# A change to a kernel

A Trainium2 kernel in raw Bass. Each change is traced through the code before it is run; then its result is given, and at the end why.

## The inputs

From the reference program:

~~~python
D_MODEL = 1024
BATCH = 1
SEQ = 256
DEPTH = 2
CHUNK = 64
EPS = 1e-6
N_A = DEPTH // 2
N_B = DEPTH - N_A
A_CHUNK = 128
A_DFF = 2 * D_MODEL
A_GROUPS = 8
A_GROUP_DIM = A_DFF // A_GROUPS
B_HEADS = 16
B_HEAD_DIM = D_MODEL // B_HEADS
N_LEFT_CHUNKS = 8
BAND = (N_LEFT_CHUNKS + 1) * CHUNK
MAX_REL = 256
ATTN_SCALE = B_HEAD_DIM ** -0.5
NEG_INF = -1e30
FFN_HIDDEN = -(-8 * D_MODEL // (3 * 256)) * 256
DEPTH_2 = 1
MEM_LEN = 256
HEAD_DIM = 64
NSA_HEADS = 8
NSA_KV_HEADS = 2
NSA_GROUP = NSA_HEADS // NSA_KV_HEADS
SB_HEADS = 8
MIX_WIDTH = (NSA_HEADS + SB_HEADS) * HEAD_DIM
CMP_LEN = 32
CMP_STRIDE = 16
CMP_HIDDEN = 256
SEL_BLOCK = 64
SEL_TOPK = 16
WINDOW = 512
Q_BLOCK = 128
ROT_DIM = HEAD_DIM // 4
ROPE_THETA = 500000.0
MEM_HEADS = 4
D_FF = 2816
NORM_EPS = 1e-6
NEG = -1e30
FORCE_SCORE = 1e4
KV_W = NSA_KV_HEADS * HEAD_DIM
IN_COLS = sum(IN_SPLITS)
_drawn_inputs = setup_inputs
def setup_inputs(seed=0):
    out = dict(first_inputs(seed))
    for name, value in second_inputs(seed + 1).items():
        if name != "x":
            out[name + "_2"] = value
    return out
def setup_inputs(seed=0):
    import zlib
    import numpy as np
    out = dict(_drawn_inputs(seed))
    spreads = {}
    factors = {'a_sgu_norm': 5.47,
     'kv_norm': 8.0,
     'b_norm': 8.0,
     'b_rel_bias': 5.303,
     'ffn_norm': 2.988,
     'nsa_q_norm_2': 8.0,
     'nsa_kc_norm_2': 8.0,
     'nsa_ks_norm_2': 8.0,
     'nsa_kw_norm_2': 8.0,
     'cmp_pos_k_2': 8.0,
     'cmp_pos_v_2': 3.128,
     'mem_x_norm_2': 8.0,
     'mem_kv_norm_2': 8.0,
     'mem_q_norm_2': 8.0,
     'mem_k_norm_2': 8.0,
     'ffn2_norm_2': 3.257}
    for name, (base, spread) in spreads.items():
        noise = np.random.default_rng([zlib.crc32(name.encode()), seed]).standard_normal(out[name].shape)
        drawn = base * np.exp(spread * noise) if base else spread * noise
        out[name] = __import__('jax').numpy.asarray(drawn.astype(out[name].dtype))
    for name, factor in factors.items():
        out[name] = (out[name] * factor).astype(out[name].dtype)
    return out
~~~

## The kernel

This version passes the check below. Parts that the changes do not touch are left out, as marked.

~~~python
from contextlib import ExitStack
import numpy as np
import concourse.bass as bass
from concourse import mybir
P = 128
F32 = mybir.dt.float32
F32R = mybir.dt.float32r
I32 = mybir.dt.int32
ALU = mybir.AluOpType
ACT = mybir.ActivationFunctionType
AX_X = mybir.AxisListType.X
TOK = 256
TT = TOK // P
D = 1024
KD = D // P
HEAD = 64
SCALE = HEAD ** -0.5
# ... lines 18 to 22 left out
FFN_BLK = 256
# ... lines 24 to 35 left out
RAW = 3
BLK = 512
(G_A, G_FFN0, G_KV, G_B, G_FFN1, G_MEMKV, G_FINAL, G_FFN2, G_MIX, G_MEMX, G_FFN3) = range(11)
GAINS = [("a_norm", 0), ("ffn_norm", 0), ("kv_norm", 0), ("b_norm", 0), ("ffn_norm", D), ("mem_kv_norm_2", 0),
# ... lines 40 to 45 stand in the diff
Z_Q, Z_KC, Z_VC, Z_KS, Z_VS, Z_KW, Z_VW, Z_G, Z_SQ, Z_SK, Z_SV = (
    0, 512, 640, 768, 896, 1024, 1152, 1280, 1304, 1816, 2328)
Z_HELD = Z_SQ + BLK
AT_SV = Z_SQ
# ... lines 50 to 56 left out
def build(nc, ins, out):
# ... lines 58 to 62 left out
        for c0 in list(range(start, n_cols, BLK)) + list(range(0, start, BLK)):
# ... lines 64 to 89 left out
    for c0 in (D, D + BLK):
# ... lines 91 to 93 left out
    for c0 in range(0, D, 256):
# ... lines 95 to 100 left out
    for c0, n in ((BLK, BLK), (0, BLK), (2 * BLK, Z_SQ - 2 * BLK)):
# ... lines 102 to 105 left out
    for c0 in (Z_SQ, Z_SK):
# ... lines 107 to 111 left out
    for c0 in (Z_SQ + 256, Z_SK + 256):
# ... lines 113 to 119 left out
    U_MOUT = len(units)
    for k0 in (4, 6, 0, 2):
        units.append((2, D, [(0, part(ins["w_out_2"], k0 * P, 2, 0, D))]))
    U_MQ = narrow(ins["mem_wq_2"])
# ... lines 124 to 140 left out
    def splits(k):
        m_at[0] += k
        return banks(k), m_at[0] - k
# ... lines 144 to 164 left out
        before = len([x for x in ACT_FREED if x < n])
# ... lines 166 to 197 left out
    C_O = blocks(2)
# ... lines 199 to 208 left out
    C_MKV = blocks(1)
# ... lines 210 to 228 left out
    N_CO = banks(2)
    T_ON.append(splits(1))
    N_P2.append(banks(2))
    N_MKT = banks(1)
# ... lines 233 to 246 stand in the diff
    T_FFN3.append(splits(2))
    C_MEMO = blocks(2)
    F.append(ffn_numbers(tr=T_FFN3))
    ACT_FREED += [n + g for n in N_S2 + N_S3 for g in range(2)]
    with ExitStack() as ctx:
        def sb(name, shape, dt=F32, where=ctx):
            return where.enter_context(nc.sbuf_tensor(name, shape, dt))
        def sem(name):
            return ctx.enter_context(nc.semaphore(name))
        acc = [ctx.enter_context(nc.psum_tensor(f"acc{i}", [P, BLK], F32)) for i in range(4)]
        tb = [ctx.enter_context(nc.psum_tensor(f"turn{i}", [P, BLK], F32)) for i in range(4)]
# ... lines 258 to 263 left out
        with ExitStack() as s:
            mqk = sb("mqk", [P, TT, 8, HEAD], where=s)
            mval = sb("mval", [P, TT, 256], where=s)
            msq = sb("msq", [P, TT, 8, HEAD], where=s)
            mqt = sb("mqt", [P, 4, TOK], where=s)
            mss = sb("mss", [P, 16], where=s)
            mrs = sb("mrs", [P, 16], where=s)
        sb("under_xt1", [P, 2 * KD * TOK])
        X = sb("X", [P, TT, D])
        xn = sb("xn", [P, TT, D])
        ident = sb("ident", [P, P])
        gain_rows = sb("gain_rows", [P, 2, D])
        ahead = sb("ahead", [P, P])
        upto = sb("upto", [P, P])
        after = sb("after", [P, P])
# ... lines 279 to 284 left out
        rstd = sb("rstd", [P, 16, 2])
        tiny = sb("tiny", [P, 1])
        mgain = sb("mgain", [P, 2, HEAD])
# ... lines 288 to 295 left out
        with ExitStack() as s:
            ht = sb("ht", [P, 2, FFN_KT, TOK], F32R, where=s)
            sg = sb("sg", [P, 2, TT, FFN_BLK], where=s)
            hh = sb("hh", [P, 2, TT, FFN_BLK], where=s)
# ... lines 300 to 310 left out
        with ExitStack() as s:
# ... lines 312 to 344 left out
            with ExitStack() as s2:
# ... lines 346 to 349 left out
        with ExitStack() as s:
            sc3 = sb("sc3", [P, 2, 2, BLK], where=s)
            pt3 = sb("pt3", [P, 2, 2, BLK], where=s)
            mx3 = sb("mx3", [P, 4, 4], where=s)
# ... lines 354 to 359 stand in the diff
        sc2 = work[:, 0:2048].rearrange("p (b e n) -> p b e n", b=2, e=2)
        on = work[:, 2048:3072].rearrange("p (t n) -> p t n", t=TT)
        cmp_s, cmp_st = xn[:, 1, 0:256], xn[:, 1, 256:512]
        s_loaded = [sem(f"loaded{i}") for i in range(RAW)]
# ... lines 364 to 368 left out
        s_used = sem("weights_used")
        s_half = sem("first_tile_summed")
        s_row = sem("x_first_tile")
        s_gain = [sem(f"gain_loaded{i}") for i in range(2)]
        s_read = sem("acc_read")
        s_turned = sem("bank_filled")
# ... lines 375 to 377 left out
        s_rstd = sem("rstd_ready")
        s_xn = sem("normed")
        s_silu = sem("silu_done")
# ... lines 381 to 383 left out
        s_max = sem("score_max")
# ... lines 385 to 388 left out
        s_xs = sem("x_scaled")
# ... lines 390 to 397 left out
        s_hsq = sem("head_squares")
        s_hrs = sem("head_rstd")
# ... lines 400 to 411 left out
        s_sbpv = sem("stick_pv")
        s_sbhi = sem("stick_high")
        s_sbo = sem("stick_low")
# ... lines 415 to 421 stand in the diff
        def xt_hl(buf):
            return lambda hl, k: xt[buf][:, hl, k, :]
        def uvt(hl, k):
# ... lines 425 to 436 left out
        def spread(ap, dims):
            return bass.AP(ap.tensor, ap.offset, [list(ap.ap[0])] + dims)
# ... lines 439 to 442 left out
        def _(sp):
            for t in range(TT):
                sp.dma_start(X[:, t, :], ins["x"][0, t * P:(t + 1) * P, :]).then_inc(s_x[t], 16)
# ... lines 446 to 452 left out
            for t in range(TT):
                if t == 0:
                    sp.wait_ge(s_row, 8)
                else:
                    sp.wait_ge(s_read, F[3]["cd"] + 2)
                sp.dma_start(out[0, t * P:(t + 1) * P, :], X[:, t, :]).then_inc(s_out, 16)
            sp.wait_ge(s_out, 16 * TT)
        @block.gpsimd
        def _(pool):
            chain = [0]
            def link(i):
                chain[0] += 1
                i.then_inc(s_pch, 1)
                pool.wait_ge(s_pch, chain[0])
            def across(src, n):
                return bass.AP(src.tensor, src.offset, [[0, P], [1, n]])
            def load_gain(g):
                if g >= 2:
                    used = g - 2
                    if used == G_FINAL:
                        pool.wait_ge(s_xs, 2)
                    else:
                        pool.wait_ge(s_xn, 2 * norms_at(used) + 2)
                name, first = GAINS[g]
                src = bass.AP(ins[name].tensor, first, [[0, P], [1, D]])
                pool.dma_start(gain_rows[:, g % 2, :], src).then_inc(s_gain[g % 2], 16)
# ... lines 479 to 491 left out
            def rsqrt_of(dst, src, n, width, ready, value, done):
                pool.wait_ge(ready, value)
                link(nc.gpsimd.tensor_scalar(src, src, 1.0 / width, EPS, ALU.mult, ALU.add))
                nc.gpsimd.tensor_tensor(dst, src, halfpow[0:src.shape[0], 0:n], ALU.pow).then_inc(done, 1)
# ... lines 496 to 530 left out
            pool.wait_ge(s_used, 2)
# ... lines 532 to 541 left out
            pool.wait_ge(s_read, F[0]["cd"] + 2)
# ... lines 543 to 552 left out
            pool.dma_start(xn[:], ins["mem_2"][0].rearrange("(t p) d -> p t d", p=P)).then_inc(s_meml, 16)
            for i, name in enumerate(("mem_q_norm_2", "mem_k_norm_2")):
                pool.dma_start(mgain[:, i], across(ins[name], HEAD)).then_inc(s_meml, 16)
# ... lines 556 to 562 left out
            pool.wait_ge(s_read, F[2]["cd"] + 2)
# ... lines 564 to 583 left out
        def _(act):
            done = [0]
            def split_to(n):
                for u in range(done[0], min(n, N_UNITS)):
                    kt, w, _ = units[u]
                    act.wait_ge(s_loaded[u % RAW], arrived[u])
                    if u >= RING:
                        act.wait_ge(s_used, u - RING + 1)
                    nc.scalar.activation(w_hi[:, u % RING, 0:kt * w], raw[:, u % RAW, 0:kt * w],
                                         ACT.Copy).then_inc(s_hi, 1)
                done[0] = max(done[0], n)
            def squares(r, t, src, ready, value, plain=None):
                act.wait_ge(ready, value)
                at = SQUARES.index((r, t))
                if at:
                    act.wait_ge(s_stat, at)
                nc.scalar.activation(xn[:, t, :] if plain is None else plain, src[:, t, :], ACT.Square,
                                     accum_out=ss[:, r, t:t + 1]).then_inc(s_stat, 1)
            def high(n, dst):
                act.wait_ge(s_turned, n + 1)
                src = tb[n % 4][:]
                if len(dst.shape) == 3:
                    src = src.rearrange("p (k n) -> p k n", k=dst.shape[1])
                nc.scalar.activation(dst, src, ACT.Copy).then_inc(s_thi, 1)
            def high_rows(tr, buf, t):
# ... lines 609 to 619 stand in the diff
                u0, c0, tr = U_FFN[f][0], F[f]["c"], F[f]["tr"]
                for b in range(FFN_NB):
# ... lines 622 to 630 stand in the diff
                    if F[f]["mem"] and b == MEM_AT - 2:
                        for t in range(TT):
                            squares(R_MEM, t, xn, s_meml, 48,
                                    xt[1][:, 1, 4 * t:4 * t + 4, :].rearrange("p k n -> p (k n)"))
                    if F[f]["mem"] and 0 <= b - MEM_AT < TT:
                        high_rows(T_MEM, 1, b - MEM_AT)
# ... lines 637 to 651 left out
            for b in range(8):
                act.wait_ge(s_used, U_WIN + 2 * b + 2)
# ... lines 654 to 656 left out
                last.then_inc(s_read, 1)
# ... lines 658 to 663 left out
            def read_values(b):
                act.wait_ge(s_used, U_V + 2 * b + 2)
# ... lines 666 to 668 left out
                last.then_inc(s_read, 1)
            def read_kq(i):
                act.wait_ge(s_used, U_KQ + i + 1)
                dst = (kt_, qt)[i % 2][:, 2 * (i // 2):2 * (i // 2) + 2, :].rearrange("p k n -> p (k n)")
                nc.scalar.activation(dst, acc[2 * (i % 2)][:], ACT.Copy).then_inc(s_kq, 1)
            def exps(i):
                g, t, js = STEPS1[i]
                nk = keys_of(t)
                for half in range(2):
                    act.wait_ge(s_max, 2 * i + half + 1)
# ... lines 679 to 705 left out
            read_kq(7)
            split_to(U_O + 4)
            exps(3)
            exps(4)
# ... lines 710 to 732 stand in the diff
            norm_stage(R_MIX, 4, F[2]["cd"], T_MIX2, U_MIN)
            def read_z(c, u_last, at, n):
                act.wait_ge(s_used, u_last + 1)
                for t in range(TT):
                    last = nc.scalar.activation(z[:, t, at:at + n], acc[2 * (c % 2) + t][:, 0:n], ACT.Copy)
                last.then_inc(s_read, 1)
            def read_sqk(b, i):
                act.wait_ge(s_used, U_SQK[b] + i + 1)
                dst = (sqt, skt)[i][:, 2 * b:2 * b + 2, :].rearrange("p k n -> p (k n)")
                nc.scalar.activation(dst, acc[2 * i][:], ACT.Copy).then_inc(s_kq, 1)
            def stick_logs(b):
                if b:
                    act.wait_ge(s_sbpv, b)
                for h in range(4):
                    n = N_SB[b] + h
                    act.wait_ge(s_turned, n + 1)
                    nc.scalar.activation(stick[:, h, :], tb[n % 4][:, 0:384], ACT.Softplus, scale=SCALE).then_inc(s_sp, 1)
            def stick_weights(b):
                for h in range(4):
                    act.wait_ge(s_tri, 4 * b + h + 1)
                    nc.scalar.activation(stick[:, h, :], tb[(N_SB[b] + h) % 4][:, 0:384], ACT.Exp,
                                         scale=SCALE).then_inc(s_afree, 1)
            def stick_high(b):
                act.wait_ge(s_used, U_SQK[1] + 2)
                act.wait_ge(s_sbpv, b + 1)
                nc.scalar.activation(pair(xt_hl(0), 0, 4 + 2 * b), acc[(3, 1)[b]][:], ACT.Copy).then_inc(s_sbhi, 1)
            def exps2(i):
                t, w, js = STEPS2[i]
                nk = keys_of(t)
                for g in range(2):
                    act.wait_ge(s_max, K_SW + 2 * i + g + 1)
                    for e, j in enumerate(js):
                        seg = slice(e * nk, (e + 1) * nk)
                        last = nc.scalar.activation(sc2[:, i % 2, g, seg], tb[(N_S2[i] + g) % 4][:, seg], ACT.Exp,
                                                    scale=SCALE, bias=nm2[:, 2 * i + g, e:e + 1],
                                                    accum_out=sum2[:, w, t, 4 * g + j:4 * g + j + 1])
                    last.then_inc(s_afree, 1)
            def exps3(t):
                for half in range(2):
                    act.wait_ge(s_max, K_MATT + 2 * t + half + 1)
# ... lines 773 to 788 stand in the diff
                nc.scalar.activation(xt[0][:, 0, 0:2, t * P:(t + 1) * P],
                                     tb[n % 4][:, 0:256].rearrange("p (k n) -> p k n", k=2), ACT.Copy).then_inc(s_thi, 1)
            split_to(U_MIN + 6)
            act.wait_ge(s_built, 3)
            nc.scalar.activation(ident_r[:], ident[:], ACT.Copy).then_inc(s_masks, 1)
            nc.scalar.activation(unseen_r[:], unseen[:], ACT.Copy).then_inc(s_masks, 1)
            nc.scalar.activation(ahead_r[:], ahead[:], ACT.Copy).then_inc(s_masks, 1)
# ... lines 796 to 803 left out
            act.wait_ge(s_read, C_MIN + 3)
# ... lines 805 to 809 left out
            nc.scalar.activation(cmp_hl[0][:], cmp_g, ACT.Copy).then_inc(s_chi, 1)
# ... lines 811 to 827 left out
            act.wait_ge(s_used, U_CMP + 4)
# ... lines 829 to 835 left out
            act.wait_ge(s_used, U_MKV + 2)
            for t in range(TT):
                src = acc[2 - 2 * t]
                nc.scalar.activation(mqk[:, t, 4:8, :], src[:, 0:256].rearrange("p (h d) -> p h d", d=HEAD),
                                     ACT.Copy)
                last = nc.scalar.activation(mval[:, t, :], src[:, 256:512], ACT.Copy)
            last.then_inc(s_read, 1)
            act.wait_ge(s_cmx, 1)
            nc.scalar.activation(cmp_s, cmp_s, ACT.Exp, scale=SCALE).then_inc(s_cexp, 1)
            split_to(U_MOUT + 4)
# ... lines 846 to 871 stand in the diff
        def _(dve):
            done = [0]
            chain = [0]
            V = nc.vector
            def link(i):
                chain[0] += 1
                i.then_inc(s_dch, 1)
                dve.wait_ge(s_dch, chain[0])
            def split_to(n):
                for u in range(done[0], min(n, N_UNITS)):
                    kt, w, _ = units[u]
                    dve.wait_ge(s_hi, u + 1)
                    V.tensor_tensor(w_lo[:, u % RING, 0:kt * w], raw[:, u % RAW, 0:kt * w],
                                    w_hi[:, u % RING, 0:kt * w].bitcast(F32), ALU.subtract).then_inc(s_lo, 1)
                done[0] = max(done[0], n)
# ... lines 887 to 894 left out
            def low_rows(tr, buf, t):
                for q in range(2):
                    low(tr[t][0] + q, tr[t][1] + q, xt_rows(buf, 1, t, q), xt_rows(buf, 0, t, q))
            def scaled(src, r, g, t, dst=None, done=None):
                dve.wait_ge(s_rstd, RSQRTS.index((r, t)) + 1)
                dve.wait_ge(s_gain[g % 2], 16 * (g // 2 + 1))
# ... lines 901 to 906 stand in the diff
                else:
                    dve.wait_ge(s_used, u_last + 1)
                for half in range(2):
                    xs = X[:, t, half * BLK:(half + 1) * BLK]
                    y = acc[2 * ((c + half) % 2) + t][:]
                    if factor is None:
                        last = V.tensor_tensor(xs, y, xs, ALU.add)
                    else:
                        last = V.scalar_tensor_tensor(xs, y, factor, xs, ALU.mult, ALU.add)
                    if t == 1:
                        last.then_inc(s_read, 1)
                    elif half == 1:
# ... lines 919 to 931 stand in the diff
                (u0, ud), c0 = U_FFN[f], F[f]["c"]
                tr = F[f]["tr"]
# ... lines 934 to 941 stand in the diff
                        low_pair(*tr[b - 1], ht_hl, 2 * (b - 1))
                    if F[f]["mem"] and b == MEM_AT - 1:
                        for t in range(TT):
                            scaled(xn, R_MEM, G_MEMKV, t)
                    if F[f]["mem"] and 0 <= b - MEM_AT < TT:
                        low_rows(T_MEM, 1, b - MEM_AT)
                low_pair(*tr[FFN_NB - 1], ht_hl, 2 * (FFN_NB - 1))
                split_to(ud + FFN_NB)
            def copy_bank(n, dst, cols=BLK):
                dve.wait_ge(s_turned, n + 1)
                V.tensor_copy(dst, tb[n % 4][:, 0:cols]).then_inc(s_tfree, 1)
# ... lines 953 to 959 left out
            def mix_steps(b):
                for pos in MIX_AT.get(b, ()):
                    what, gp, i = MIX_ORDER[pos]
                    n = N_MIX + pos
                    if what == "mix":
                        dve.wait_ge(s_turned, n + 1)
                        V.tensor_tensor(mixed[:], tb[n % 4][:], sgu_gain[:, gp * BLK:(gp + 1) * BLK],
                                        ALU.mult).then_inc(s_tfree, 1)
# ... lines 968 to 976 left out
            for b in range(8):
                dve.wait_ge(s_read, C_WIN + b + 1)
# ... lines 979 to 983 left out
                if b == 3:
                    V.tensor_reduce(ss[:, 15, :], vss[:], AX_X, ALU.add).then_inc(s_vstat, 1)
                split_to(min(U_WIN + 2 * b + 6, U_WOUT + 2))
                if b == 4:
                    dve.wait_ge(s_built, 4)
                    dve.wait_ge(s_rstd, 3)
                    for t in range(TT):
                        V.tensor_scalar(w_spr[:, t], w_sp[:], rstd[:, 15, t:t + 1], None, ALU.mult).then_inc(s_spr, 1)
# ... lines 992 to 1001 left out
            def shift(i):
                g, t, js = STEPS1[i]
                nk, nh = keys_of(t), len(js)
                for half in range(2):
                    n = N_S1[i] + half
                    dve.wait_ge(s_turned, n + 1)
                    s3 = sc1[:, i % 2, half, :].rearrange("p (h k) -> p h k", h=nh)
                    V.scalar_tensor_tensor(s3, tb[n % 4][:].rearrange("p (h k) -> p h k", h=nh), SCALE,
                                           rel_bias(t, half, js, nk), ALU.mult, ALU.add).then_inc(s_tfree, 1)
                    dve.wait_ge(s_tfree, n + 1)
                    link(V.tensor_reduce(mx1[:, 2 * i + half, 0:nh], s3, AX_X, ALU.max))
                    V.tensor_scalar(nm1[:, 2 * i + half, 0:nh], mx1[:, 2 * i + half, 0:nh], -1.0, None,
                                    ALU.mult).then_inc(s_max, 1)
# ... lines 1015 to 1019 left out
            def heads_out(t, g):
# ... lines 1021 to 1024 left out
                V.tensor_tensor(xn[:, t, g * BLK:(g + 1) * BLK].rearrange("p (h d) -> p h d", d=HEAD),
                                acc[2 * t + 1][:].rearrange("p (h d) -> p h d", d=HEAD),
                                spread(rs, [[1, 8], [0, HEAD]]), ALU.mult).then_inc(s_o, 1)
# ... lines 1028 to 1051 left out
            heads_out(0, 1)
            shares(4)
            shift(5)
            low_out(0, 1)
# ... lines 1056 to 1082 stand in the diff
            dve.wait_ge(s_mixl, 16 * 11)
            link(V.tensor_copy(posf[:], posi[:]))
            link(V.tensor_tensor(ang[:], spread(posf[:], [[1, 3], [0, 8]]), spread(freq[:], [[0, 3], [1, 8]]), ALU.mult))
            for i in range(2):
                link(V.tensor_scalar(turns[:, i], ang[:], 1.0 / TWO_PI, 0.25 * i, ALU.mult, ALU.add))
            link(V.tensor_scalar(turns[:], turns[:], ROUND, None, ALU.add))
            link(V.tensor_scalar(turns[:], turns[:], -ROUND, None, ALU.add))
# ... lines 1090 to 1104 left out
            dve.wait_ge(s_read, C_MIN + 2)
            head_squares(parts[0:2])
            split_to(U_MIN + 8)
            dve.wait_ge(s_read, C_MIN + 3)
            head_squares(parts[2:3])
            for t in range(TT):
# ... lines 1111 to 1114 left out
                else:
                    r.then_inc(s_hsq, 1)
# ... lines 1117 to 1120 left out
            for i in range(2):
                for g in range(2):
                    V.tensor_tensor(cmp_g[:, i, :, 16 * g:16 * g + N_CMP],
                                    spread(cmp_a[:, i, g, :], [[1, 16], [8, N_CMP]]),
                                    spread(pe_t[:, i, :], [[1, 16], [0, N_CMP]]), ALU.add).then_inc(s_cg, 1)
            split_to(U_MIN + 10)
            dve.wait_ge(s_hrs, 1)
            dve.wait_ge(s_trig, 2)
            link(V.tensor_copy(trig[:, :, :, 1, :], trig[:, :, :, 0, :]))
            for t in range(TT):
                for i, (h0, nh, c0) in enumerate(parts):
                    heads = nr[:, t, h0:h0 + nh, :]
# ... lines 1133 to 1165 left out
            for i in range(2):
                dve.wait_ge(s_turned, N_HEADS + i + 1)
# ... lines 1168 to 1190 left out
            def compressed_heads():
                n = N_CKV
                dve.wait_ge(s_turned, n + 1)
                V.tensor_copy(kcn[:, 2, :], tb[n % 4][0:32, 0:HEAD]).then_inc(s_tfree, 1)
                dve.wait_ge(*freed(n))
                link(V.tensor_tensor(kcn[:, 0, :], kcn[:, 2, :], kcn[:, 2, :], ALU.mult))
                V.tensor_reduce(hss[0:32, 24:25], kcn[:, 0, :], AX_X, ALU.add).then_inc(s_hsq, 1)
                dve.wait_ge(s_turned, n + 2)
                V.tensor_tensor(vbd[:], spread(tb[(n + 1) % 4][:], [[0, 8], [1, HEAD]]),
                                spread(heads_of[:], [[1, 8], [0, HEAD]]), ALU.mult).then_inc(s_tfree, 1)
            def compressed_keys():
                dve.wait_ge(s_hrs, 2)
# ... lines 1203 to 1207 left out
            def compressed_scores():
                for g in range(2):
                    n = N_CS + g
                    dve.wait_ge(s_turned, n + 1)
                    V.tensor_tensor(shares[:, :, g],
                                    tb[n % 4][:, 0:P].rearrange("p (t j n) -> p t j n", t=2, j=4),
                                    spread(cmp_add[:], [[16, 2], [0, 4], [1, 16]]), ALU.add).then_inc(s_tfree, 1)
                dve.wait_ge(*freed(N_CS + 1))
                link(V.tensor_reduce(cmx[:], rows, AX_X, ALU.max))
                V.tensor_tensor(rows, rows, spread(cmx[:], [[1, 16], [0, 16]]), ALU.subtract).then_inc(s_cmx, 1)
            def compressed_shares():
                dve.wait_ge(s_cexp, 1)
                for g in range(2):
                    p4 = shares[:, :, g]
                    V.tensor_tensor(p4, p4, spread(cmp_keep[:], [[16, 2], [0, 4], [1, 16]]), ALU.mult).then_inc(s_cp, 1)
# ... lines 1223 to 1230 left out
            def compressed_out():
                for t in range(TT):
                    n = N_CO + t
                    dve.wait_ge(s_turned, n + 1)
                    V.tensor_tensor(heads3(on[:, t, :]), heads3(tb[n % 4][:]), per_head(wgt[:, 0, t, :]), ALU.mult
                                    ).then_inc(s_tfree, 1)
            def largest(n, nh, mx, nm):
                dve.wait_ge(s_turned, n + 1)
                link(V.tensor_reduce(mx, tb[n % 4][:].rearrange("p (h k) -> p h k", h=nh), AX_X, ALU.max))
                V.tensor_scalar(nm, mx, -SCALE, None, ALU.mult).then_inc(s_max, 1)
# ... lines 1241 to 1249 left out
            def part_out(w, t):
                last_step = 2 * t + (t + 1) * w + t
                link(V.reciprocal(rs2[:, w, t], sum2[:, w, t]))
                link(V.tensor_tensor(wgt[:, w + 1, t], spread(gate[:, t, w + 1:w + 2], [[3, 8]]), rs2[:, w, t], ALU.mult))
                dve.wait_ge(s_pv, K_SW + 2 * last_step + 2)
                V.tensor_tensor(heads3(xn[:, t, w * BLK:(w + 1) * BLK]), heads3(acc[1 + 2 * w][:]),
                                per_head(wgt[:, w + 1, t, :]), ALU.mult).then_inc(s_swr, 1)
            def sum_out(t):
                dve.wait_ge(*freed(N_CO + t))
                dve.wait_ge(s_swr, 2 * t + 2)
                link(V.tensor_tensor(on[:, t, :], on[:, t, :], xn[:, t, 0:BLK], ALU.add))
# ... lines 1261 to 1281 stand in the diff
                V.tensor_copy(mqt[:, 0:2, t * P:(t + 1) * P], tb[n % 4][:, 0:256].rearrange("p (k n) -> p k n", k=2)
# ... lines 1283 to 1289 stand in the diff
            def memory_out(t):
                link(V.reciprocal(rs3[:, t, :], sum3[:, t, :]))
                dve.wait_ge(s_pv, K_MATT + 2 * t + 2)
                V.tensor_tensor(xn[:, t, 0:256].rearrange("p (h d) -> p h d", d=HEAD),
                                acc[2 + t][:, 0:256].rearrange("p (h d) -> p h d", d=HEAD),
                                spread(rs3[:, t, :], [[1, 4], [0, HEAD]]), ALU.mult).then_inc(s_o, 1)
            def low_memo(t):
                n, m = T_MEMO[t]
                hi, lo = [xt[0][:, x, 0:2, t * P:(t + 1) * P] for x in range(2)]
                dve.wait_ge(s_thi, m + 1)
                V.tensor_tensor(lo, tb[n % 4][:, 0:256].rearrange("p (k n) -> p k n", k=2), hi.bitcast(F32),
                                ALU.subtract).then_inc(s_tfree, 1)
# ... lines 1302 to 1326 left out
            low_on(0)
            shares2(5)
            memory_keys()
            part_out(1, 1)
# ... lines 1331 to 1365 stand in the diff
                residual(7, F[3]["cd"], N_UNITS - 1, t, 0.5)
        @block.tensor
        def _(pe):
            mm = nc.tensor.matmul
            def take(n):
                if n >= 4:
                    pe.wait_ge(*freed(n - 4))
                return tb[n % 4]
            def turn(n, sources, before=None):
# ... lines 1375 to 1379 left out
                last.then_inc(s_turned, 1)
# ... lines 1381 to 1387 left out
            def by_columns_unit(u, c, src, k0, last_k):
                kt, n, _ = units[u]
                if k0 == 0 and c >= 2:
                    pe.wait_ge(s_read, c - 1)
# ... lines 1392 to 1397 left out
                last.then_inc(s_used, 1)
# ... lines 1399 to 1401 left out
            def by_columns_start(u0, c, src, tr, hooks={}):
                for t in range(TT):
                    tok = slice(t * P, (t + 1) * P)
                    pe.wait_ge(*freed(tr[t][0] + 1))
                    for i in range(4):
# ... lines 1407 to 1411 left out
                        elif k0 == 0 and b >= 2:
                            pe.wait_ge(s_read, b - 1)
# ... lines 1414 to 1416 left out
                        if t == 1:
                            last.then_inc(s_used, 1)
            def by_rows_all(u0, n_units, c, src, ready=None, second=None, tail=None, before_tile=None):
                def unit(i, tiles):
                    u = u0 + i
                    for half in range(2):
# ... lines 1423 to 1429 left out
                        if half == 0 and i == 0 and tiles[0] == 0:
                            pe.wait_ge(s_read, c)
                    return last
                n_tail = min(RING, n_units)
                pe.wait_ge(s_read, c - 1)
                for i in range(n_units - n_tail):
# ... lines 1436 to 1440 left out
                    unit(i, [0, 1]).then_inc(s_used, 1)
# ... lines 1442 to 1456 left out
            def turn_rows(tr, g, t, ready=None):
                pe.wait_ge(s_xn, 2 * norms_at(g) + t + 1)
                for q in range(2):
                    turn(tr[t][0] + q, [xn[:, t, k * P:(k + 1) * P] for k in range(4 * q, 4 * q + 4)])
# ... lines 1461 to 1755 left out
            def mixed_tile(t, half, nsa):
                for i in range(2 * nsa, 2 * nsa + 2):
                    u = U_MOUT + i
                    pe.wait_ge(s_lo, u + 1)
                    for k in range(2):
                        at = (4 + 2 * i + k) % KD
# ... lines 1762 to 1821 left out
            pe.wait_ge(s_read, C_MKV + 1)
# ... lines 1823 to 1836 left out
            def turn_mem(n, i, tiles, at):
                pe.wait_ge(s_mq, at)
                turn(n, [mqk[:, t, 4 * i + 2 * k:4 * i + 2 * k + 2, :] for k in range(2) for t in tiles])
            def memory_query(t):
                pe.wait_ge(s_lo, U_MQ + 1)
                pe.wait_ge(*freed(T_MX[t][0] + 1))
                if t == 0:
                    pe.wait_ge(s_row, 6)
                else:
                    pe.wait_ge(s_read, C_MO + 2)
                for k in range(KD):
                    last = product(acc[t][:, 0:256], [xt[0][:, hl, k, t * P:(t + 1) * P] for hl in range(2)],
                                   weights(U_MQ, k, 256), k == 0, k == KD - 1)
                last.then_inc(s_used if t else s_mqd, 1)
            def memory_scores(t):
                pe.wait_ge(*freed(N_MQT[t]))
                two = [take(N_S3[t] + half) for half in range(2)]
                for j in range(2):
                    for half in range(2):
                        rows = slice(HEAD * half, HEAD * half + HEAD)
                        last = mm(two[half][:, j * TOK:(j + 1) * TOK], mqt[rows, j, t * P:(t + 1) * P], mqt[rows, 2 + j, :],
                                  start=True, stop=True)
                        if j == 1:
                            last.then_inc(s_turned, 1)
            def memory_turn(t):
                for half in range(2):
                    pe.wait_ge(*freed(N_S3[t] + half))
                    turn(N_P3[t] + half, [sc3[:, t, half, e * P:(e + 1) * P] for e in range(4)])
            def memory_values(t):
                for half in range(2):
                    pe.wait_ge(*freed(N_P3[t] + half))
                    for j in range(2):
                        h = 2 * j + half
                        for kk in range(2):
                            last = mm(acc[2 + t][:, h * HEAD:(h + 1) * HEAD], pt3[:, t, half, j * TOK + kk * P:j * TOK + kk * P + P],
                                      mval[:, kk, h * HEAD:(h + 1) * HEAD], start=kk == 0, stop=kk == 1)
                    last.then_inc(s_pv, 1)
            def turn_memo(t):
                pe.wait_ge(s_o, 7 + t)
                turn(T_MEMO[t][0], [xn[:, t, k * P:(k + 1) * P] for k in range(2)])
# ... lines 1877 to 1884 stand in the diff
                                       weights(U_MEMO, k, D, half * BLK, BLK), k == 0, k == 1)
                last.then_inc(s_used if t else s_half, 1)
            pe.wait_ge(s_swr, 3)
            mixed_tile(1, 0, 0)
            turn_mem(N_MKT, 1, range(TT), 1)
            turn_on(1)
            mixed_tile(1, 1, 0)
            pe.wait_ge(*freed(T_ON[1][0]))
            turn_rows(T_MX, G_MEMX, 0)
# ... lines 1894 to 1908 stand in the diff
            turn_rows(T_FFN3, G_FFN3, 0)
            ffn(3, G_FFN3, None, {(0, 0): lambda: turn_memo(1), (0, 1): lambda: memo_tile(1)})
_WEIGHTS = ["a_w_in", "a_w_out", "w_kv", "b_w_q", "b_w_o", "ffn_w_gate_up", "ffn_w_down", "ffn1_wg_2", "ffn1_wu_2",
            "ffn1_wd_2", "w_in_2", "cmp_w1_k_2", "cmp_w1_v_2", "cmp_w2_k_2", "cmp_w2_v_2", "w_out_2", "mem_wq_2",
# ... lines 1913 to 1937 left out
~~~

## The check

Each version is built for the chip and then run in the instruction-level simulator with its race detector on. The run must end, and the outputs must be finite and agree with the reference within bounds. A version can fail by a data race, a semaphore race, a deadlock, NaN or inf, wrong values, a read of memory that it has not written, or a refusal by the build. The simulator fills memory that was never written with NaN and refuses most reads of bytes that still belong to an earlier tile.

## Change 1, to the kernel above

~~~diff
--- before.py
+++ after.py
@@ -40,6 +40,7 @@
          ("final_norm", 0), ("ffn1_norm_2", 0), ("mix_norm_2", 0), ("mem_x_norm_2", 0), ("ffn2_norm_2", 0)]
 (R_A, R_FFN0, R_KV, R_FFN1, R_MEM, R_FINAL, R_FFN2, R_MIX, R_MEMX, R_FFN3) = range(10)
 R_GATE = 15
+R_FFN = (R_FFN0, R_FFN1, R_FFN2, R_FFN3)
 SQUARES = ([(r, t) for r in range(5) for t in range(2)] + [(5, 0), (6, 0), (5, 1), (6, 1)]
            + [(r, t) for r in range(7, 10) for t in range(2)])
 RSQRTS = SQUARES[:2] + [(R_GATE, 0)] + SQUARES[2:]
@@ -233,14 +234,13 @@
     T_ON.append(splits(1))
     C_MO = blocks(2)
     K_MATT = 24
-    T_MX, N_MQT, N_S3, N_P3, T_MEMO = [splits(2)], [], [], [], []
+    T_MX, N_MQT, N_S3, N_P3, T_MEMO = [splits(2), splits(2)], [], [], [], []
     N_MQT.append(banks(1))
     N_S3.append(banks(2))
-    T_MX.append(splits(2))
     N_P3.append(banks(2))
-    T_MEMO.append(splits(1))
     N_MQT.append(banks(1))
     N_S3.append(banks(2))
+    T_MEMO.append(splits(1))
     N_P3.append(banks(2))
     T_FFN3 = [splits(2)]
     T_MEMO.append(splits(1))
@@ -354,6 +354,10 @@
             nm3 = sb("nm3", [P, 4, 4], where=s)
             sum3 = sb("sum3", [P, TT, 4], where=s)
             rs3 = sb("rs3", [P, TT, 4], where=s)
+            eff3 = sb("eff3", [P, TT, 4], where=s)
+        with ExitStack() as s:
+            sb("under_squares", [P, 13860], where=s)
+            squares_out = sb("squares_out", [P, D], where=s)
         nr = work[:, 0:1536].rearrange("p (t h d) -> p t h d", t=TT, d=HEAD)
         cmp_a = work[:, 1536:2048].rearrange("p (c g i) -> p c g i", c=2, g=2)
         cmp_g = work[:, 2048:3072].rearrange("p (c l n) -> p c l n", c=2, l=16)
@@ -415,7 +419,6 @@
         s_swr = sem("sel_win_read")
         s_mq = sem("mem_heads_ready")
         s_mqd = sem("mem_queries_done")
-        s_mqr = sem("mem_queries_read")
         s_dch = sem("vector_chain")
         s_pch = sem("pool_chain")
         s_out = sem("stored")
@@ -609,11 +612,12 @@
                 for q in range(2):
                     high(tr[t][0] + q, xt_rows(buf, 0, t, q))
             def norm_stage(r, w, c, tr, u_next, between=(2, 3, 4)):
-                squares(r, 0, X, s_row, w + 1)
+                plain = squares_out[:] if r in R_FFN else None
+                squares(r, 0, X, s_row, w + 1, plain)
                 split_to(u_next + between[0])
                 high_rows(tr, 0, 0)
                 split_to(u_next + between[1])
-                squares(r, 1, X, s_read, c + 2)
+                squares(r, 1, X, s_read, c + 2, plain)
                 split_to(u_next + between[2])
                 high_rows(tr, 0, 1)
             def ffn(f):
@@ -622,9 +626,11 @@
                     act.wait_ge(s_used, u0 + 2 * b + 2)
                     if b >= 2:
                         act.wait_ge(s_read, c0 + b - 1)
+                    if b == 0:
+                        act.wait_ge(s_rstd, RSQRTS.index((R_FFN[f], 1)) + 1)
                     for t in range(TT):
                         nc.scalar.activation(sg[:, b % 2, t, :], acc[2 * ((c0 + b) % 2) + t][:, 0:FFN_BLK],
-                                             ACT.Silu).then_inc(s_silu, 1)
+                                             ACT.Silu, scale=rstd[:, R_FFN[f], t:t + 1]).then_inc(s_silu, 1)
                     split_to(u0 + 2 * b + 6)
                     if b >= 1:
                         high(tr[b - 1][0], pair(ht_hl, 0, 2 * (b - 1)))
@@ -710,23 +716,23 @@
             high_out(1, 0)
             exps(5)
             high_out(0, 1)
-            squares(R_FFN1, 0, X, s_row, 3)
+            squares(R_FFN1, 0, X, s_row, 3, squares_out[:])
             high_out(1, 1)
             split_to(U_O + 6)
             high_rows(F[1]["norm"], 0, 0)
             split_to(U_O + 7)
-            squares(R_FFN1, 1, X, s_read, C_O + 2)
+            squares(R_FFN1, 1, X, s_read, C_O + 2, squares_out[:])
             split_to(U_O + 8)
             high_rows(F[1]["norm"], 0, 1)
             ffn(1)
             u_next = U_FFN[2][0]
             squares(R_FINAL, 0, X, s_row, 4)
-            squares(R_FFN2, 0, X, s_xs, 1)
+            squares(R_FFN2, 0, X, s_xs, 1, squares_out[:])
             split_to(u_next + 2)
             high_rows(F[2]["norm"], 0, 0)
             squares(R_FINAL, 1, X, s_read, F[1]["cd"] + 2)
             split_to(u_next + 3)
-            squares(R_FFN2, 1, X, s_xs, 2)
+            squares(R_FFN2, 1, X, s_xs, 2, squares_out[:])
             split_to(u_next + 4)
             high_rows(F[2]["norm"], 0, 1)
             ffn(2)
@@ -773,16 +779,10 @@
                     for j in range(2):
                         seg = slice(j * TOK, (j + 1) * TOK)
                         last = nc.scalar.activation(sc3[:, t, half, seg], tb[(N_S3[t] + half) % 4][:, seg], ACT.Exp,
-                                                    scale=SCALE, bias=nm3[:, 2 * t + half, j:j + 1],
+                                                    scale=eff3[:, t, 2 * j + half:2 * j + half + 1],
+                                                    bias=nm3[:, 2 * t + half, j:j + 1],
                                                     accum_out=sum3[:, t, 2 * j + half:2 * j + half + 1])
                     last.then_inc(s_afree, 1)
-            def read_mq(t):
-                if t == 0:
-                    act.wait_ge(s_mqd, 1)
-                else:
-                    act.wait_ge(s_used, U_MQ + 1)
-                nc.scalar.activation(mqk[:, t, 0:4, :], acc[t][:, 0:256].rearrange("p (h d) -> p h d", d=HEAD),
-                                     ACT.Copy).then_inc(s_mqr, 1)
             def high_memo(t):
                 n = T_MEMO[t][0]
                 act.wait_ge(s_turned, n + 1)
@@ -846,26 +846,24 @@
             exps2(4)
             exps2(5)
             high(T_ON[0][0], xt_rows(0, 0, 0, 0))
-            squares(R_MEMX, 0, X, s_row, 6)
             high(T_ON[1][0], xt_rows(0, 0, 1, 0))
+            squares(R_MEMX, 0, X, s_row, 6, squares_out[:])
             split_to(U_MQ + 1)
             high_rows(T_MX, 0, 0)
-            read_mq(0)
             split_to(U_MQ + 2)
-            squares(R_MEMX, 1, X, s_read, C_MO + 2)
+            high_rows(T_MX, 0, 1)
+            squares(R_MEMX, 1, X, s_read, C_MO + 2, squares_out[:])
             exps3(0)
-            high_rows(T_MX, 0, 1)
             split_to(U_MQ + 3)
-            read_mq(1)
             high_memo(0)
+            exps3(1)
             split_to(U_MQ + 4)
-            exps3(1)
-            split_to(U_MQ + 5)
-            squares(R_FFN3, 0, X, s_row, 7)
+            squares(R_FFN3, 0, X, s_row, 7, squares_out[:])
             high_rows(T_FFN3, 0, 0)
             high_memo(1)
+            split_to(U_MQ + 5)
+            squares(R_FFN3, 1, X, s_read, C_MEMO + 2, squares_out[:])
             split_to(U_MQ + 6)
-            squares(R_FFN3, 1, X, s_read, C_MEMO + 2)
             high_rows(T_FFN3, 0, 1)
             ffn(3)
         @block.vector
@@ -901,6 +899,9 @@
                 dst = xn if dst is None else dst
                 V.scalar_tensor_tensor(dst[:, t, :], src[:, t, :], rstd[:, r, t:t + 1], gain_rows[:, g % 2, :],
                                        ALU.mult, ALU.mult).then_inc(s_xn if done is None else done, 1)
+            def gained(g, t):
+                dve.wait_ge(s_gain[g % 2], 16 * (g // 2 + 1))
+                V.tensor_tensor(xn[:, t, :], X[:, t, :], gain_rows[:, g % 2, :], ALU.mult).then_inc(s_xn, 1)
             def residual(w, c, u_last, t, factor=None):
                 if t == 0:
                     dve.wait_ge(s_half, w + 1)
@@ -919,13 +920,14 @@
                         last.then_inc(s_row, 1)
             def norm_stage(w, c, u_last, factor, r, g, tr, between=(2, 3, 4)):
                 u_next = u_last + 1
+                normed = (lambda t: gained(g, t)) if r in R_FFN else lambda t: scaled(X, r, g, t)
                 residual(w, c, u_last, 0, factor)
-                scaled(X, r, g, 0)
+                normed(0)
                 split_to(u_next + between[0])
                 low_rows(tr, 0, 0)
                 residual(w, c, u_last, 1, factor)
                 split_to(u_next + between[1])
-                scaled(X, r, g, 1)
+                normed(1)
                 split_to(u_next + between[2])
                 low_rows(tr, 0, 1)
             def ffn(f):
@@ -934,8 +936,8 @@
                 for b in range(FFN_NB):
                     dve.wait_ge(s_silu, TT * (FFN_NB * f + b + 1))
                     for t in range(TT):
-                        last = V.tensor_tensor(hh[:, b % 2, t, :], acc[2 * ((c0 + b) % 2) + t][:, FFN_BLK:2 * FFN_BLK],
-                                               sg[:, b % 2, t, :], ALU.mult)
+                        last = V.scalar_tensor_tensor(hh[:, b % 2, t, :], acc[2 * ((c0 + b) % 2) + t][:, FFN_BLK:2 * FFN_BLK],
+                                                      rstd[:, R_FFN[f], t:t + 1], sg[:, b % 2, t, :], ALU.mult, ALU.mult)
                     last.then_inc(s_read, 1)
                     split_to(u0 + 2 * b + 6)
                     if b >= 1:
@@ -1056,27 +1058,27 @@
             shares(5)
             residual(2, C_O, U_O + 3, 0)
             heads_out(1, 1)
-            scaled(X, R_FFN1, G_FFN1, 0)
+            gained(G_FFN1, 0)
             low_out(1, 1)
             split_to(U_O + 6)
             low_rows(F[1]["norm"], 0, 0)
             residual(2, C_O, U_O + 3, 1)
             split_to(U_O + 7)
-            scaled(X, R_FFN1, G_FFN1, 1)
+            gained(G_FFN1, 1)
             split_to(U_O + 8)
             low_rows(F[1]["norm"], 0, 1)
             ffn(1)
             u_next = U_FFN[2][0]
             residual(3, F[1]["cd"], u_next - 1, 0)
             scaled(X, R_FINAL, G_FINAL, 0, X, s_xs)
-            scaled(X, R_FFN2, G_FFN2, 0)
+            gained(G_FFN2, 0)
             split_to(u_next + 2)
             low_rows(F[2]["norm"], 0, 0)
             residual(3, F[1]["cd"], u_next - 1, 1)
             scaled(X, R_FINAL, G_FINAL, 1, X, s_xs)
             split_to(u_next + 3)
             split_to(u_next + 4)
-            scaled(X, R_FFN2, G_FFN2, 1)
+            gained(G_FFN2, 1)
             low_rows(F[2]["norm"], 0, 1)
             ffn(2)
             norm_stage(4, F[2]["cd"], U_MIN - 1, 0.5, R_MIX, G_MIX, T_MIX2)
@@ -1261,21 +1263,32 @@
                 V.tensor_tensor(on[:, t, :], on[:, t, :], xn[:, t, BLK:D], ALU.add).then_inc(s_o, 1)
             def low_on(t):
                 low(T_ON[t][0], T_ON[t][1], xt_rows(0, 1, t, 0), xt_rows(0, 0, t, 0))
-            def norm_heads(i, tiles, sums, at):
-                heads = mqk[:, tiles, 4 * i:4 * i + 4, :]
-                squared = msq[:, tiles, 4 * i:4 * i + 4, :]
-                nt = heads.shape[1]
+            def memory_keys():
+                heads, squared, sums = mqk[:, :, 4:8, :], msq[:, :, 4:8, :], mss[:, 8:16]
+                dve.wait_ge(s_read, C_MKV + 1)
                 link(V.tensor_tensor(squared, heads, heads, ALU.mult))
-                V.tensor_reduce(mss[:, sums].rearrange("p (t h) -> p t h", t=nt), squared, AX_X, ALU.add).then_inc(s_hsq, 1)
-                link(V.tensor_tensor(heads, heads, spread(mgain[:, i, :], [[0, nt], [0, 4], [1, HEAD]]), ALU.mult))
-                dve.wait_ge(s_hrs, at)
-                V.tensor_tensor(heads, heads, spread(mrs[:, sums], [[4, nt], [1, 4], [0, HEAD]]), ALU.mult).then_inc(s_mq, 1)
-            def memory_keys():
-                dve.wait_ge(s_read, C_MKV + 1)
-                norm_heads(1, slice(0, TT), slice(8, 16), 3)
+                V.tensor_reduce(sums.rearrange("p (t h) -> p t h", t=TT), squared, AX_X, ALU.add).then_inc(s_hsq, 1)
+                link(V.tensor_tensor(heads, heads, spread(mgain[:, 1, :], [[0, TT], [0, 4], [1, HEAD]]), ALU.mult))
+                dve.wait_ge(s_hrs, 3)
+                V.tensor_tensor(heads, heads, spread(mrs[:, 8:16], [[4, TT], [1, 4], [0, HEAD]]), ALU.mult).then_inc(s_mq, 1)
             def memory_queries(t):
-                dve.wait_ge(s_mqr, t + 1)
-                norm_heads(0, slice(t, t + 1), slice(4 * t, 4 * t + 4), 4 + t)
+                dve.wait_ge(*((s_used, U_MQ + 1) if t else (s_mqd, 1)))
+                raw_q = acc[t][:, 0:256].rearrange("p (h d) -> p h d", d=HEAD)
+                V.tensor_tensor(mqk[:, t, 0:4, :], raw_q, spread(mgain[:, 0, :], [[0, 4], [1, HEAD]]), ALU.mult
+                                ).then_inc(s_mq, 1)
+                link(V.tensor_copy(msq[:, t, 0:4, :], raw_q))
+            def query_squares(t):
+                sums = mss[:, 4 * t:4 * t + 4]
+                rx = rstd[:, R_MEMX, t:t + 1]
+                link(V.tensor_tensor(msq[:, t, 4:8, :], msq[:, t, 0:4, :], msq[:, t, 0:4, :], ALU.mult))
+                link(V.tensor_reduce(sums, msq[:, t, 4:8, :], AX_X, ALU.add))
+                dve.wait_ge(s_rstd, RSQRTS.index((R_MEMX, t)) + 1)
+                V.scalar_tensor_tensor(sums, sums, rx, spread(rx, [[0, 4]]), ALU.mult, ALU.mult).then_inc(s_hsq, 1)
+            def query_scale(t):
+                rx = rstd[:, R_MEMX, t:t + 1]
+                dve.wait_ge(s_hrs, 4 + t)
+                link(V.scalar_tensor_tensor(eff3[:, t, :], mrs[:, 4 * t:4 * t + 4], SCALE, spread(rx, [[0, 4]]), ALU.mult,
+                                            ALU.mult))
             def turned_queries(t):
                 n = N_MQT[t]
                 dve.wait_ge(s_turned, n + 1)
@@ -1283,7 +1296,14 @@
                               ).then_inc(s_tfree, 1)
             def shift3(t):
                 for half in range(2):
-                    largest(N_S3[t] + half, 2, mx3[:, 2 * t + half, 0:2], nm3[:, 2 * t + half, 0:2])
+                    n = N_S3[t] + half
+                    mx = mx3[:, 2 * t + half, 0:2]
+                    dve.wait_ge(s_turned, n + 1)
+                    link(V.tensor_reduce(mx, tb[n % 4][:].rearrange("p (h k) -> p h k", h=2), AX_X, ALU.max))
+                    if half == 0:
+                        query_scale(t)
+                    V.scalar_tensor_tensor(nm3[:, 2 * t + half, 0:2], mx, -1.0, eff3[:, t, half::2], ALU.mult, ALU.mult
+                                           ).then_inc(s_max, 1)
             def shares3(t):
                 for half in range(2):
                     copy_bank(N_P3[t] + half, pt3[:, t, half, :])
@@ -1331,35 +1351,36 @@
             sum_out(1)
             residual(5, C_MO, U_MOUT + 3, 0)
             copy_bank(N_MKT, mqt[:, 2:4, :].rearrange("p k n -> p (k n)"))
+            gained(G_MEMX, 0)
             low_on(1)
-            scaled(X, R_MEMX, G_MEMX, 0)
             split_to(U_MQ + 1)
             low_rows(T_MX, 0, 0)
+            residual(5, C_MO, U_MOUT + 3, 1)
+            gained(G_MEMX, 1)
             memory_queries(0)
-            residual(5, C_MO, U_MOUT + 3, 1)
+            low_rows(T_MX, 0, 1)
             turned_queries(0)
+            query_squares(0)
             shift3(0)
-            scaled(X, R_MEMX, G_MEMX, 1)
             split_to(U_MQ + 2)
-            low_rows(T_MX, 0, 1)
             shares3(0)
-            split_to(U_MQ + 3)
-            memory_out(0)
-            low_memo(0)
             memory_queries(1)
             turned_queries(1)
+            query_squares(1)
+            memory_out(0)
             shift3(1)
+            low_memo(0)
             split_to(U_MQ + 4)
+            shares3(1)
             residual(6, C_MEMO, U_MEMO, 0)
-            shares3(1)
-            scaled(X, R_FFN3, G_FFN3, 0)
+            gained(G_FFN3, 0)
             memory_out(1)
             low_rows(T_FFN3, 0, 0)
             low_memo(1)
             split_to(U_MQ + 5)
             residual(6, C_MEMO, U_MEMO, 1)
+            gained(G_FFN3, 1)
             split_to(U_MQ + 6)
-            scaled(X, R_FFN3, G_FFN3, 1)
             low_rows(T_FFN3, 0, 1)
             ffn(3)
             for t in range(TT):
@@ -1877,8 +1898,6 @@
             def memo_tile(t):
                 pe.wait_ge(s_lo, U_MEMO + 1)
                 pe.wait_ge(*freed(T_MEMO[t][0]))
-                if t == 1:
-                    pe.wait_ge(s_mqr, 2)
                 for half in range(2):
                     for k in range(2):
                         last = product(acc[2 * ((C_MEMO + half) % 2) + t][:], [xt[0][:, hl, k, t * P:(t + 1) * P] for hl in range(2)],
@@ -1894,15 +1913,15 @@
             mixed_tile(1, 0, 1)
             mixed_tile(1, 1, 1)
             memory_query(0)
+            turn_rows(T_MX, G_MEMX, 1)
             turn_mem(N_MQT[0], 0, (0,), 2)
             memory_scores(0)
-            turn_rows(T_MX, G_MEMX, 1)
+            memory_query(1)
             memory_turn(0)
-            memory_query(1)
+            turn_mem(N_MQT[1], 0, (1,), 3)
             memory_values(0)
+            memory_scores(1)
             turn_memo(0)
-            turn_mem(N_MQT[1], 0, (1,), 3)
-            memory_scores(1)
             memo_tile(0)
             memory_turn(1)
             memory_values(1)
~~~

### Trace

1. The hunks in order.
 - `R_FFN` is a new tuple of row indices.
 - Bank numbers: both `T_MX` splits now come first, and `T_MEMO[0]` moves after `N_S3[1]`.
 - SBUF: new `eff3` [128,2,4] and an overlaid `squares_out` [128,1024] above `under_squares`. Semaphore `s_mqr` is dropped.
 - ACT: `squares` for the FFN rows and for MEMX writes `squares_out`. `ffn` waits on `s_rstd` at b==0 and applies Silu with `scale=rstd`. `exps3` takes `scale=eff3`. `read_mq` is removed and the tail reordered.
 - DVE: new `gained` (X * gain into `xn`, `s_xn`). `norm_stage` calls it for `R_FFN`. `hh` gets a factor `rstd`. FFN1, FFN2, MEMX and FFN3 use `gained`. Memory queries are rewritten on `mqk`, `msq`, `mss`, `eff3` and `nm3`. The tail is reordered.
 - PE: the wait on `s_mqr` goes and the memory tail is reordered.

2. Bank order. DVE, ACT and PE should visit banks in number order. New numbers relative to base: T_MX0 0-1, T_MX1 2-3, MQT0 4, S3_0 5-6, P3_0 7-8, MQT1 9, S3_1 10-11, MEMO0 12, P3_1 13-14. PE runs `turn_rows` 0, `turn_rows` 1, `turn_mem`, scores 0, `memory_turn(0)`, `turn_mem` 1, scores 1, `turn_memo(0)`, `memory_turn(1)`. The sequence matches.

3. `squares_out`, reused by each t. Does the second square overwrite the first unordered? `if at: act.wait_ge(s_stat, at)` makes every square wait for all earlier ones. That closes write against write. Its overlay begins above the 13860 floats of `under_squares`. Some neighbouring sizes are in lines left out, so no total can be formed.

4. FFN factor. Gate and up projections are linear in the normed row, so Silu(r*g) times r*u restores the row factor. ACT waits for `RSQRTS.index((R_FFN[f], 1)) + 1`. DVE reads the same `rstd` only after `s_silu`, which follows that wait. For f=0..3 the index names the right row. The `[P,1]` operands for ACT scale and for the DVE scalar are legal, and each DVE instruction has one PSUM tensor. Closed.

5. Query algebra. `mqk` holds raw*gain; `mss` holds sum(raw²)*rx²; `mrs` is its rsqrt with EPS; `eff3 = mrs*SCALE*rx`. Scores times `eff3` equal the former normalised scores times SCALE. `nm3 = -mx*eff3[:, t, half::2]` picks 0,2 for half 0 and 1,3 for half 1, matching column `2 * j + half` in `exps3`. `eff3` is written under `link` in `query_scale` at half 0, before either `s_max` increment. Closed.

6. Removed `s_mqr` waits. Can `memo_tile(1)` overwrite `acc[1]` or `acc[3]` too early? It follows `turn_memo(1)`, which waits `s_o` >= 8. That increment comes from `memory_out(1)`, after `memory_queries(1)` whose last read of `acc[1]` is under `link`. `memo_tile(0)` is covered likewise by `memory_out(0)` and `s_o` >= 7. `turn_mem` waits on `s_mq` 2 and 3: one from keys, then one per query. Closed.

7. Deadlock in the tail. `query_squares(0)` needs rstd (MEMX,0), from ACT's square after `s_row` 6, before the query stages. `query_squares(1)` needs (MEMX,1). ACT issues that after `s_read` C_MO+2, which DVE's `residual(5,...,1)` supplies earlier. `exps3(0)` follows that square and waits on `shift3(0)`, which needs `s_hrs` 4. Pool's own order for these is in lines left out. Nothing printed forms a cycle.

8. `gained` and X. In `norm_stage` with t=0, DVE now issues: `last = V.scalar_tensor_tensor(xs, y, factor, xs, ...)` (or the add) for columns 0:512, then for 512:1024 with `last.then_inc(s_row, 1)`. Next comes `dve.wait_ge(s_gain[g % 2], 16 * (g // 2 + 1))`, then `V.tensor_tensor(xn[:, t, :], X[:, t, :], gain_rows..., ALU.mult)`. Is the X write complete before that read? The old `scaled` began with `dve.wait_ge(s_rstd, ...)`. That value needed Pool's rsqrt, which needed ACT's square, which waited on `s_row` from the residual, so DVE came back round to its own completed write. The new function drops that wait with nothing in its place.

9. Could `s_gain` supply the order by accident? For FFN2, g=7, the wait is `s_gain[1]` >= 64. `load_gain(7)` has used=5 and waits `s_xn` at `2 * norms_at(5) + 2`, an earlier norm. For FFN3, g=10, used=8, which is MIX, also earlier. Neither depends on the present residual. The wait can already be met when DVE reaches it.

10. Does the queue itself give the order? The Trainium skill's Vector engine page says that the DRAIN does not make a same-engine read-after-write safe. It says one intervening DVE op or a semaphore removes the stale reads it measured, but in `norm_stage` nothing stands between the second half's write and `gained`. The first half's write has one op after it, yet no semaphore. The kernel itself uses `link` or an own-semaphore wait in many places where DVE reads what it has just written, as in `dve.wait_ge(*freed(n))` before `kcn` is squared and `dve.wait_ge(s_tfree, n + 1)` before the `mx1` reduction. So this pair is unordered.

11. The same shape elsewhere. FFN2: `scaled(X, R_FINAL, G_FINAL, 0, X, s_xs)` writes X in place and `gained(G_FFN2, 0)` reads it next. Formerly the (FFN2,0) rstd hung on `s_xs` 1. `residual(5, ..., 1)` then `gained(G_MEMX, 1)`, and `residual(6, ..., 1)` then `gained(G_FFN3, 1)`, are adjacent too. For MEMX t=0 a `copy_bank` lies between, waiting on PE's turn, not on the X write. For FFN1 t=0 `heads_out(1, 1)` lies between; its opening lines are left out.

12. Does `gained` collide on `xn` with an ACT square? `squares(R_FINAL, t, ...)` still writes `xn[:, t]`, but the preceding `scaled(X, R_FINAL, ...)` waits for its rstd. The other rows go to `squares_out`. Closed.

13. Weighing. The algebra, bank numbers and PE order hold. The fault is the read of X in `gained` directly after DVE's own write, with no completion wait. It appears at every `gained` whose residual precedes it immediately, the first being the norm stage before the first FFN if that stage is reached through `norm_stage` (its call is in lines left out), and certainly by FFN2. The ordering is absent on every schedule, so a race detector should report it before any value comparison. The forecast is a data race on X between two Vector instructions.

Verdict before the run: it fails with a data race (chance of passing: 8 in 100).

### Result

The version failed with a data race.

~~~text
RaceCondition: Single-core race (core 0)
READ(X) without proper synchronization with prior op WRITE(X) which is DVE instruction #82, but this READ is only synchronized with DVE instructions through #81.
Prior Instruction I-2195 : DVE TensorTensor wait:S[first_tile_summed]>=1 out=[dt.float32@X_set:[[2048, 128], [1, 512]]] in=[dt.float32@acc0_set:[[512, 128], [1, 512]], dt.float32@X_set:[[2048, 128], [1, 512]]] op=AluOpType.add 
Current Instruction I-2198 : DVE TensorTensor wait:S[gain_loaded1]>=16 out=[dt.float32@xn_set:[[2048, 128], [1, 1024]]] in=[dt.float32@X_set:[[2048, 128], [1, 1024]], dt.float32@gain_rows_set+1024:[[2048, 128], [1, 1024]]] op=AluOpType.mult  update:S[normed]++1
~~~

## Trying a fix

Step 8 found it: I-2198 is `gained(G_FFN0, 0)`, whose `gain_loaded1>=16` orders nothing on X. I-2195, DVE #82, is the half-0 add of `residual`; synchronization reaches only #81. `residual` must await its own increments; step 11's in-place FFN2 pair needs `s_xs`.

~~~diff
--- before.py
+++ after.py
@@ -919,4 +919,5 @@
                     elif half == 1:
                         last.then_inc(s_row, 1)
+                dve.wait_ge(*((s_read, c + 2) if t else (s_row, w + 1)))
             def norm_stage(w, c, u_last, factor, r, g, tr, between=(2, 3, 4)):
                 u_next = u_last + 1
@@ -1072,4 +1073,5 @@
             residual(3, F[1]["cd"], u_next - 1, 0)
             scaled(X, R_FINAL, G_FINAL, 0, X, s_xs)
+            dve.wait_ge(s_xs, 1)
             gained(G_FFN2, 0)
             split_to(u_next + 2)
@@ -1079,4 +1081,5 @@
             split_to(u_next + 3)
             split_to(u_next + 4)
+            dve.wait_ge(s_xs, 2)
             gained(G_FFN2, 1)
             low_rows(F[2]["norm"], 0, 1)
~~~

Each `residual` now waits for its last half: `s_row` w+1 for tile 0, `s_read` c+2 for tile 1. ACT's squares already wait for these counts, and the increments precede the waits, so no new cycle appears. FFN2 waits for the in-place scaling through `s_xs` 1 and 2. The remaining risk is a second fault hidden by the first, chiefly in the `squares_out` overlay or Pool's left-out order. Passing is likelier than not. Chance of passing: 77 in 100.

The patched version passed the check.

The run confirms that no race or later fault remains in the simulator; it was not run on a chip. The patch cures the fault and adds more order than needed: `residual` also waits before `scaled` and in the last stage, and the wait for `s_xs` 2 repeats an order that DVE's `split_to(u_next + 4)` already gives, since ACT splits that unit after its own wait for `s_xs` 2. In the forecast, "ACT's squares already wait for these counts" fails for w=7, where SP waits; for w=0 and w=1 it rests on calls in lines left out. In the cause, "must" is too strong: a wait in `gained` could serve. The FFN2 waits were not run alone.

## Why change 1 failed

The rule comes from the message: a read on DVE must be synchronized with DVE's earlier write, and issue order alone does not count. Before the change `s_rstd` protected these lines, because its value came from the residual's or the in-place scaling's own increment.

The Trainium skill's Vector engine page measured stale reads for a `[P,1]` scalar and for a read of the tail just written. Here the reader starts at column 0 and an add lies after the named write, so harm on a chip is unclear.

The trace in hindsight. The forecast was right, by the right cause. Steps 8 to 10 decided it: the dropped `s_rstd` wait, an `s_gain` value that can already be met, and no order from the queue. The message settles the doubt in step 13, "if that stage is reached through `norm_stage`": the first report is at FFN0. It names the half-0 write, where step 10 stressed the half-1 write; both are unordered. Step 10's "nothing stands between" holds for tile 0 only: for tile 1 `split_to(u_next + between[1])` stands there, and it does not order the write of X.

Step 12 is false where it says "The other rows go to `squares_out`": `plain` is None for `R_MIX`, so its squares still write `xn`. That stage uses `scaled`, so nothing is harmed. Step 2 checks only PE's order, and its premise does not hold for ACT: ACT runs `high_memo(0)` (bank 12) before `exps3(1)` (banks 10-11). The patched version leaves that order as it is and passes.

Step 11 rested partly on the left-out opening of `heads_out`, and step 7 on Pool's left-out order; the patched version shows no deadlock there. The trace named no second fault, and the run showed none.

To carry over. When a change drops a wait, here one on a statistic, check whether that wait also ordered other accesses that remain, such as the engine's own earlier write of an operand before its next read. Any other wait that follows from the completion of that write can take its place.
